# A change to a kernel

A Trainium2 kernel in Tile. Each change is traced through the code before it is run; then its result is given, and at the end why.

## The inputs

From the reference program:

~~~python
D_MODEL = 1024
BATCH = 1
SEQ = 512
DEPTH = 2
N_MEM = 256
HEAD_DIM = 64
MIX_WIDTH = D_MODEL
MEM_HEADS = 4
MEM_WIDTH = MEM_HEADS * HEAD_DIM
MAIN_WIDTH = MIX_WIDTH - MEM_WIDTH
SB_HEADS = MAIN_WIDTH // HEAD_DIM
CONV_WIDTH = 3
D_FF = -(-8 * D_MODEL // (3 * 256)) * 256
N_A_LAYERS = DEPTH // 2
N_B_LAYERS = DEPTH - N_A_LAYERS
BLOCK_Q = 128
EPS = 1e-6
kernel_name = "shortconv_stickbreaking_yoco_hybrid"
_drawn_inputs = setup_inputs
def setup_inputs(seed: int = 0) -> dict:
    key = jax.random.key(seed)
    ks = jax.random.split(key, 16)
    f32 = jnp.float32
    def nrm(k, shape, fan_in):
        return jax.random.normal(k, shape, f32) * (fan_in ** -0.5)
    def gain(k, shape):
        return jnp.ones(shape, f32) + 0.02 * jax.random.normal(k, shape, f32)
    x = jax.random.normal(ks[0], (BATCH, SEQ, D_MODEL), f32)
    mem = jax.random.normal(ks[1], (BATCH, N_MEM, D_MODEL), f32)
    return {
        "x": x,
        "mem": mem,
        "mix_norm": gain(ks[2], (DEPTH, D_MODEL)),
        "a_in": nrm(ks[3], (N_A_LAYERS, D_MODEL, 3 * MAIN_WIDTH + MEM_WIDTH), D_MODEL),
        "conv_w": nrm(ks[4], (N_A_LAYERS, CONV_WIDTH, MAIN_WIDTH), CONV_WIDTH),
        "b_in": nrm(ks[5], (N_B_LAYERS, D_MODEL, MAIN_WIDTH + MEM_WIDTH), D_MODEL),
        "kv_norm": gain(ks[6], (D_MODEL,)),
        "w_kv_shared": nrm(ks[7], (D_MODEL, 2 * MAIN_WIDTH), D_MODEL),
        "w_mem_kv": nrm(ks[8], (DEPTH, D_MODEL, 2 * MEM_WIDTH), D_MODEL),
        "w_o": nrm(ks[9], (DEPTH, MIX_WIDTH, D_MODEL), MIX_WIDTH),
        "ffn_norm": gain(ks[10], (DEPTH, D_MODEL)),
        "w_gate": nrm(ks[11], (DEPTH, D_MODEL, D_FF), D_MODEL),
        "w_up": nrm(ks[12], (DEPTH, D_MODEL, D_FF), D_MODEL),
        "w_down": nrm(ks[13], (DEPTH, D_FF, D_MODEL), D_FF),
        "mem_norm": gain(ks[14], (D_MODEL,)),
        "final_norm": gain(ks[15], (D_MODEL,)),
    }
def setup_inputs(seed=0):
    import zlib
    import numpy as np
    out = dict(_drawn_inputs(seed))
    spreads = {}
    factors = {'kv_norm': 19.279, 'ffn_norm': 3.429, 'mem_norm': 8.0, 'final_norm': 8.218}
    for name, (base, spread) in spreads.items():
        noise = np.random.default_rng([zlib.crc32(name.encode()), seed]).standard_normal(out[name].shape)
        drawn = base * np.exp(spread * noise) if base else spread * noise
        out[name] = __import__('jax').numpy.asarray(drawn.astype(out[name].dtype))
    for name, factor in factors.items():
        out[name] = (out[name] * factor).astype(out[name].dtype)
    return out
~~~

## The kernel

This version passes the check below.

~~~python
import heapq
from contextlib import ExitStack
import concourse.bass as bass
import concourse.tile as tile
from concourse import mybir
from concourse.masks import make_identity
from concourse._compat import with_exitstack
F32 = mybir.dt.float32
F32R = mybir.dt.float32r
BF16 = mybir.dt.bfloat16
AF = mybir.ActivationFunctionType
ALU = mybir.AluOpType
AX = mybir.AxisListType
P = 128
D = 1024
S = 512
NT = S // P
KT = D // P
M = 256
NM = M // P
HD = 64
MAIN = 768
MEMW = 256
PAIRS = MAIN // P
CONV = 3
EPS = 1e-6
SCALE = 0.125
A_B, A_U, A_Q, A_C = 0, MAIN, 2 * MAIN, 2 * MAIN + MEMW
HI, LO = 0, 1
A_BUFS = 25
W_BUFS = 9
RAW_BUFS = 2
T_BUFS = 9
BIG_BUFS = 2
FF_GROUPS = ((0, 4), (4, 8), (8, 11))
SEVEN = FF_GROUPS[:2]
TAIL = 3
WARM = 18
STICK_PACE = 4900
MEM_PACE = 12000, 10000
TURN_PACE = 600
LAG_OUT = 8000
LAG_OUT_LATE = 6000
LAG_DOWN = 8000
LAG_MEM = 6000
LAG_NEXT = 3000
LAG_SECOND = 3000
TURN_AFTER = 2
SUM_AFTER = 5
class Lanes:
    def __init__(self):
        self.now = 0
        self.heap = []
        self.n = 0
        self.live = set()
    def spawn(self, gen, after=0):
        self.n += 1
        self.live.add(gen)
        heapq.heappush(self.heap, (self.now + after, self.n, gen))
        return gen
    def step(self, gen):
        try:
            return next(gen)
        except StopIteration:
            self.live.discard(gen)
            return None
    def pump(self):
        while self.heap and self.heap[0][0] <= self.now:
            due, n, gen = heapq.heappop(self.heap)
            wait = self.step(gen)
            if wait is not None:
                heapq.heappush(self.heap, (max(due + wait, self.now - 2000), n, gen))
    def finish(self, *gens):
        for gen in gens:
            while gen in self.live:
                self.step(gen)
        self.heap = [e for e in self.heap if e[2] in self.live]
        heapq.heapify(self.heap)
    def until(self, gen, ready):
        while not ready():
            assert gen in self.live
            self.step(gen)
@with_exitstack
def trunk(ctx: ExitStack, tc: tile.TileContext, x, x_t, mem, by_partition, a_in, b_in,
          w_kv_shared, w_mem_kv, w_o, w_gate, w_up, w_down, final_norm, out):
    nc = tc.nc
    lanes = Lanes()
    const = ctx.enter_context(tc.tile_pool(name="const", bufs=1))
    wpool = ctx.enter_context(tc.tile_pool(name="wpool", bufs=2))
    apool = ctx.enter_context(tc.tile_pool(name="apool", bufs=A_BUFS))
    tpool = ctx.enter_context(tc.tile_pool(name="tpool", bufs=T_BUFS))
    small = ctx.enter_context(tc.tile_pool(name="small", bufs=8))
    ps = ctx.enter_context(tc.tile_pool(name="ps", bufs=4, space=bass.MemoryType.PSUM))
    def slot(shape, dtype, name):
        return apool.tile(shape, dtype, tag="a", name=name)
    def t2(shape, dtype, name):
        return tpool.tile(shape, dtype, tag="t2", name=name)
    def acc(name):
        return ps.tile([P, 512], F32, tag="acc", name=name, bufs=4)
    def att(name):
        return ps.tile([P, 512], F32, tag="att", name=name, bufs=4)
    def mm(dst, a, b, start, stop):
        nc.tensor.matmul(dst, a, b, start=start, stop=stop)
        n = 1
        for d in dst.shape[1:]:
            n *= d
        lanes.now += n
    def transpose(dst, src, idn):
        keep(nc.tensor.transpose(dst, src, idn))
        lanes.now += P
    ordered = [True]
    def keep(ins):
        if ordered[0]:
            tc.keep_in_program_order(ins)
    def hi_of(dst, src):
        keep(nc.scalar.activation(dst, src, AF.Copy))
    def lo_of(dst, src, hi):
        keep(nc.vector.tensor_tensor(dst, src, hi.bitcast(F32), ALU.subtract))
    nw = [0]
    def raw_tile(shape):
        nw[0] += 1
        return wpool.tile(shape, F32, tag="raw", name=f"raw{nw[0]}", bufs=RAW_BUFS)
    def big_tile(shape, dtype, name):
        return wpool.tile(shape, dtype, tag="big", name=name, bufs=BIG_BUFS)
    def split(raw, nk, n):
        nw[0] += 1
        h = wpool.tile([P, nk, n], F32R, tag="w", name=f"wh{nw[0]}", bufs=W_BUFS)
        l = wpool.tile([P, nk, n], F32R, tag="w", name=f"wl{nw[0]}", bufs=W_BUFS)
        hi_of(h, raw)
        lo_of(l, raw, h)
        return h, l
    def load_cols(w, c0, parts=1):
        raw = raw_tile([P, KT, 256])
        n = 256 // parts
        for i in range(parts):
            nc.sync.dma_start(raw[:, :, i * n:(i + 1) * n],
                              w[:, c0 + i * n:c0 + (i + 1) * n].rearrange("(k p) c -> p k c", p=P))
        return raw
    def cols(w, c0, raw=None):
        raw = load_cols(w, c0) if raw is None else raw
        return [lambda h=h: split(raw[:, :, h * P:(h + 1) * P], KT, P) for h in range(2)]
    def rows(w, pieces, c0, n):
        for i in range(0, len(pieces), 2):
            two = pieces[i:i + 2]
            nk = len(two[0])
            raw = raw_tile([P, 2 * nk, n])
            if len(two) == 2 and two[1][0] == two[0][-1] + 1:
                spans = [(0, two[0] + two[1])]
            else:
                spans = [(j * nk, kts) for j, kts in enumerate(two)]
            for at, kts in spans:
                nc.sync.dma_start(raw[:, at:at + len(kts), :],
                                  w[kts[0] * P:(kts[-1] + 1) * P, c0:c0 + n].rearrange("(k p) c -> p k c", p=P))
            for j, kts in enumerate(two):
                yield kts, split(raw[:, j * nk:j * nk + len(kts), :], len(kts), n)
    xt = [const.tile([P, D], F32, name=f"x{t}") for t in range(NT)]
    def load_x(t):
        nc.sync.dma_start(xt[t], x[0, t * P:(t + 1) * P, :])
    ident = const.tile([P, P], F32, name="ident")
    make_identity(nc, ident)
    minus_half = const.tile([P, 1], F32, name="minus_half")
    nc.gpsimd.memset(minus_half, -0.5)
    p_cols = const.tile([P, 66], F32, name="p_cols")
    nc.scalar.dma_start(p_cols, by_partition)
    g_mix = [p_cols[:, 0:8], p_cols[:, 8:16]]
    g_ffn = [p_cols[:, 16:24], p_cols[:, 24:32]]
    g_kv, cw, g_mem = p_cols[:, 32:40], p_cols[:, 40:58], p_cols[:, 58:66]
    first_x = [slot([P, 2, S], F32, f"xt{g}") for g in range(KT // 2)]
    first_w = [raw_tile([P, 4, 512]) for _ in range(2)]
    def first_of(k, n):
        return first_x[k // 2][:, k % 2:k % 2 + n, :], first_w[k // 4][:, k % 4:k % 4 + n, :]
    for k, n, queue in ((0, 1, nc.scalar), (1, 1, nc.scalar), (2, 2, nc.sync), (4, 2, nc.sync), (6, 2, nc.sync)):
        fx, fw = first_of(k, n)
        some = slice(k * P, (k + n) * P)
        nc.sync.dma_start(fx, x_t[some, :].rearrange("(k p) t -> p k t", p=P))
        queue.dma_start(fw, a_in[0, some, A_Q:A_Q + 512].rearrange("(k p) c -> p k c", p=P))
    for t in range(NT):
        load_x(t)
    warm = att("warm")
    for i in range(WARM):
        transpose(warm[:, i % 4 * P:(i % 4 + 1) * P], ident, ident)
    def load_table(func, after):
        nc.scalar.activation(small.tile([P, 1], F32, tag="table", name=f"table_{func}"), after, func)
    def sum_tile(name):
        return small.tile([P, 2], F32, tag="ss", name=f"ss_{name}")
    def square_sum(ss, xrow, hf, name, dve=False):
        row = xrow[:, hf * 512:(hf + 1) * 512]
        junk = tpool.tile([P, 512], BF16, tag="junk", name=f"junk_{name}{hf}", bufs=2)
        if dve:
            keep(nc.vector.scalar_tensor_tensor(junk, row, 1.0 / D, row, ALU.mult, ALU.mult,
                                                accum_out=ss[:, hf:hf + 1]))
        else:
            keep(nc.scalar.activation(junk, row, AF.Square, scale=1.0 / 32.0, accum_out=ss[:, hf:hf + 1]))
    def rstd_of(ss, name, r=None):
        m = small.tile([P, 1], F32, tag="ms", name=f"ms_{name}")
        keep(nc.vector.tensor_scalar(m, ss[:, 0:1], ss[:, 1:2], EPS, ALU.add, ALU.add))
        r = small.tile([P, 1], F32, tag="rstd", name=f"rstd_{name}") if r is None else r
        nc.gpsimd.tensor_tensor(r, m, minus_half, ALU.pow)
        return r
    class Feat:
        def __init__(self, name, width):
            self.per = 1024 // width
            self.name = name
            self.t = [[slot([P, self.per, width], F32R, f"{name}{hl}{g}")
                       for g in range(KT // self.per)] for hl in "hl"]
        def at(self, kt, hl, lo, hi):
            return self.t[hl][kt // self.per][:, kt % self.per, lo:hi]
    class Normed:
        def __init__(self, into, lag, paired=False):
            self.into, self.lag, self.paired = into, lag, paired
            self.name = into[0][0].name
            self.xn = {}
            self.chains = []
        def add(self, t, src, r):
            xn = slot([P, D], F32, f"xn_{self.name}{t}")
            keep(nc.vector.tensor_scalar(xn[:, 0:512], src[:, 0:512], r, None, ALU.mult))
            keep(nc.scalar.activation(xn[:, 512:D], src[:, 512:D], AF.Copy, scale=r))
            self.xn[t] = xn
            if t % 2:
                after = self.lag + (LAG_SECOND if t > 1 else 0)
                self.chains.append([lanes.spawn(g, after + i * LAG_NEXT)
                                    for i, g in enumerate(self.turn(t // 2))])
        def turn(self, tp):
            two = [self.xn.pop(2 * tp + u) for u in range(2)]
            banks = []
            def split(i, g):
                feat, gain = self.into[i]
                parts = []
                for j in range(2):
                    k = 2 * g + j
                    parts.append([feat.at(k, hl, tp * 256, (tp + 1) * 256) for hl in (HI, LO)]
                                 + [banks[g][:, j * 256:(j + 1) * 256], gain[:, k:k + 1]])
                for group in ([parts] if self.paired else [[p] for p in parts]):
                    for h, _, src, gc in group:
                        keep(nc.scalar.activation(h, src, AF.Copy, scale=gc))
                    for h, l, src, gc in group:
                        keep(nc.vector.scalar_tensor_tensor(l, src, gc, h.bitcast(F32), ALU.mult, ALU.subtract))
            def first():
                for g in range(KT // 2):
                    b = att(f"tr_{self.name}{tp}{g}")
                    banks.append(b)
                    for j in range(2):
                        for u in range(2):
                            transpose(b[:, (2 * j + u) * P:(2 * j + u + 1) * P],
                                      two[u][:, (2 * g + j) * P:(2 * g + j + 1) * P], ident)
                    split(0, g)
                    if g < KT // 2 - 1:
                        yield TURN_PACE
            def other(i):
                for g in range(KT // 2):
                    split(i, g)
                    yield TURN_PACE
            return [first()] + [other(i) for i in range(1, len(self.into))]
    def three(dst, a, b, first, last):
        mm(dst, a(HI), b(HI), first, False)
        mm(dst, a(HI), b(LO), False, False)
        mm(dst, a(LO), b(HI), False, last)
    def by_feature(dst, w, feat, lo, hi):
        for k in range(KT):
            three(dst, lambda hl: w[hl][:, k, :], lambda hl: feat.at(k, hl, lo, hi), k == 0, k == KT - 1)
            lanes.pump()
    class Opening:
        def __init__(self, make, first, second):
            self.make = make
            self.first, self.second = first, second
        def prepare(self):
            self.gets = self.first() + self.second()
            self.w = [get() for get in self.gets[:2]]
        def run(self, feat, chains):
            banks = []
            for s0, s1, need in ((0, 256, chains[0]), (256, 512, chains[1])):
                lanes.finish(need[0])
                for i in range(4):
                    if i == len(self.w):
                        self.w.append(self.gets[i]())
                    if i == len(banks):
                        banks.append(self.make(i))
                    by_feature(banks[i][:, s0:s1], self.w[i], feat, s0, s1)
            return banks
    def by_token(w, pieces, c0, n, lhs, ntok, name, done, tail=1):
        banks = [acc(f"{name}{t}") for t in range(ntok)]
        got = []
        nk = sum(len(p) for p in pieces)
        at = 0
        for i, (kts, wp) in enumerate(rows(w, pieces, c0, n)):
            got.append((at, kts, wp))
            at += len(kts)
            if i >= len(pieces) - tail and i != len(pieces) - 1:
                continue
            for t in range(ntok):
                for a, ks, (wh, wl) in got:
                    for j, k in enumerate(ks):
                        three(banks[t][:, :n], lambda hl: lhs(k, hl, t), lambda hl: (wh, wl)[hl][:, j, :],
                              a + j == 0, a + j == nk - 1)
                        lanes.pump()
                if i == len(pieces) - 1:
                    done(t, banks[t])
            got = []
    def normed(t, src, into, name, dve):
        ss = sum_tile(name)
        for hf in range(2):
            square_sum(ss, src, hf, name, dve[hf])
        into.add(t, src, rstd_of(ss, name))
    hmix = Feat("hmix0", S)
    wide = [[None] * (KT // 2) for _ in "hl"]
    def parts_x(k, lo_only=False):
        fx = first_of(k, 1)[0][:, 0, :]
        h, l, g = hmix.at(k, HI, 0, S), hmix.at(k, LO, 0, S), g_mix[0][:, k:k + 1]
        if k == 0 and not lo_only:
            keep(nc.vector.tensor_scalar(h, fx, g, None, ALU.mult))
        elif not lo_only:
            keep(nc.scalar.activation(h, fx, AF.Copy, scale=g))
        return lambda: keep(nc.vector.scalar_tensor_tensor(l, fx, g, h.bitcast(F32), ALU.mult, ALU.subtract))
    def parts_w(k, n):
        g = k // 2
        if k % 2 == 0:
            for hl in (HI, LO):
                wide[hl][g] = wpool.tile([P, 2, 512], F32R, tag="w", name=f"wf{'hl'[hl]}{g}", bufs=W_BUFS)
        h, l = [wide[hl][g][:, k % 2:k % 2 + n, :] for hl in (HI, LO)]
        fw = first_of(k, n)[1]
        hi_of(h, fw)
        lo_of(l, fw, h)
    banks = [acc(f"pa{i}") for i in range(4)]
    def first_mm(i, k, a, b):
        mm(banks[i], wide[a][k // 2][:, k % 2, i * P:(i + 1) * P], hmix.at(k, b, 0, S),
           (k, a, b) == (0, HI, HI), (k, a, b) == (KT - 1, HI, LO))
    for k in range(2):
        low = parts_x(k)
        parts_w(k, 1)
        low()
        for a, b in ((HI, HI), (LO, HI), (HI, LO)):
            for i in range(4):
                first_mm(i, k, a, b)
    for g in range(1, KT // 2):
        low = parts_x(2 * g)
        parts_w(2 * g, 2)
        low()
        parts_x(2 * g + 1)()
        if g == 1:
            for k in (2, 3):
                for a, b in ((HI, HI), (LO, HI), (HI, LO)):
                    for i in range(4):
                        first_mm(i, k, a, b)
    ordered[0] = False
    u_raw = load_cols(a_in[0], A_U)
    memt = [slot([P, D], F32, f"mem{m}") for m in range(NM)]
    for m in range(NM):
        nc.sync.dma_start(memt[m], mem[0, m * P:(m + 1) * P, :])
    rx = const.tile([P, NT], F32, name="rx")
    scales = big_tile([P, 4, S], F32, "scales")
    r_row, r2_row, r_all = (scales[:, i, :] for i in range(3))
    nc.gpsimd.memset(r_all, 1.0)
    ssx = [sum_tile(f"x{t}") for t in range(NT)]
    for t in range(NT):
        for hf in range(2):
            square_sum(ssx[t], xt[t], hf, f"x{t}", hf == 1)
        rstd_of(ssx[t], f"x{t}", rx[:, t:t + 1])
        part = r_all[:, t * P:(t + 1) * P]
        nc.vector.tensor_scalar(part, part, rx[:, t:t + 1], None, ALU.mult)
    for i in range(4):
        for k in range(KT // 2, KT):
            for a, b in ((HI, HI), (LO, HI), (HI, LO)):
                first_mm(i, k, a, b)
    row = att("tr_r")
    for t in range(NT):
        transpose(row[:, t * P:(t + 1) * P], r_all[:, t * P:(t + 1) * P], ident)
    nc.scalar.activation(r_row, row, AF.Copy)
    nc.scalar.activation(r2_row, row, AF.Square)
    memT = Feat("memT", M)
    nm = Normed([(memT, g_mem)], LAG_MEM)
    for m in range(NM):
        normed(m, memt[m], nm, f"m{m}", (False, False))
    def queries(b, name):
        q = slot([P, 2, S], F32R, name)
        for hh in range(2):
            r = hh * HD
            own, other = slice(r, r + HD), slice(HD - r, P - r)
            nc.scalar.activation(q[own, hh, :], b[own, :], AF.Copy, scale=SCALE)
            nc.vector.scalar_tensor_tensor(q[other, hh, :], b[own, :], SCALE, q[own, hh, :].bitcast(F32),
                                           ALU.mult, ALU.subtract)
        return q
    def keys(b, kd, kl):
        for hh in range(2):
            r = hh * HD
            own, other = slice(r, r + HD), slice(HD - r, P - r)
            hi_of(kd[own, hh, :], b[own, :])
            hi_of(kd[other, hh, :], b[own, :])
            lo_of(kl[own, hh, :], b[own, :], kd[own, hh, :])
    def scores_of(dst, q, hh, t, kd, kl):
        mm(dst, q[:, hh, t * P:(t + 1) * P], kd, True, False)
        mm(dst, q[:, hh, t * P:(t + 1) * P], kl, False, True)
    def zero_rows(kl):
        for hh in range(2):
            nc.gpsimd.memset(kl[HD - hh * HD:P - hh * HD, hh, :].bitcast(F32), 0.0)
    def mem_kv(layer):
        mk = []
        mv = slot([P, 2, 4, 2, HD], F32R, f"mv{layer}")
        w = w_mem_kv[layer]
        for c, get in enumerate(cols(w, 0)):
            b = acc(f"mk{layer}{c}")
            by_feature(b[:, :M], get(), memT, 0, M)
            k = slot([P, 4, M], F32R, f"mk{layer}{c}")
            zero_rows(k[:, 2:4, :])
            keys(b[:, :M], k[:, 0:2, :], k[:, 2:4, :])
            mk.append(k)
        def done(t, b):
            src = b[:, :MEMW].rearrange("p (h d) -> p h d", h=4)
            hi_of(mv[:, t, :, HI, :], src)
            lo_of(mv[:, t, :, LO, :], src, mv[:, t, :, HI, :])
        by_token(w, [[0, 1, 2, 3], [4, 5, 6, 7]], MEMW, MEMW,
                 lambda k, hl, t: memT.at(k, hl, t * P, (t + 1) * P), NM, f"mv{layer}", done)
        return mk, mv
    def stacked_pv(pv, r, yf, name):
        tmp = t2([P, S], F32, f"pv_{name}")
        nc.scalar.activation(tmp[r:r + HD, :], pv[HD:P, :], AF.Copy)
        nc.vector.tensor_tensor(yf[r:r + HD, :], pv[0:HD, :], tmp[r:r + HD, :], ALU.add)
    def split_y(yf, name):
        y = slot([P, 2, S], F32R, name)
        hi_of(y[:, HI, :], yf)
        lo_of(y[:, LO, :], yf, y[:, HI, :])
        return y
    def mem_attention(qs, layer, ys, pace):
        mk, mv = mkv[layer]
        prob, pT, yfs = {}, {}, {}
        def scores(head, tp):
            pair, nm = head // 2, f"{layer}{head}{tp}"
            sc = att(f"sc{nm}")
            for u in range(2):
                t = 2 * tp + u
                scores_of(sc[:, u * M:(u + 1) * M], qs[pair], head % 2, t, mk[pair][:, head % 2, :],
                          mk[pair][:, 2 + head % 2, :])
            sc3 = sc.rearrange("p (u m) -> p u m", u=2)
            mx = small.tile([P, 2], F32, tag="mx", name=f"mx{nm}")
            nc.vector.tensor_reduce(mx, sc3, axis=AX.X, op=ALU.max, negate=True)
            if layer == 0:
                nc.vector.tensor_tensor(mx, mx, rx[:, 2 * tp:2 * tp + 2], ALU.mult)
            pr = t2([P, 2, M], F32, f"pr{nm}")
            sm = small.tile([P, 2], F32, tag="sm", name=f"sm{nm}")
            for u in range(2):
                nc.scalar.activation(pr[:, u, :], sc3[:, u, :], AF.Exp, bias=mx[:, u:u + 1],
                                     scale=rx[:, 2 * tp + u:2 * tp + u + 1] if layer == 0 else 1.0,
                                     accum_out=sm[:, u:u + 1])
            rs = small.tile([P, 2], F32, tag="rs", name=f"rs{nm}")
            nc.vector.reciprocal(rs, sm)
            for u in range(2):
                nc.vector.tensor_scalar(pr[:, u, :], pr[:, u, :], rs[:, u:u + 1], None, ALU.mult)
            prob[head, tp] = pr
            if (head, tp) == (3, 1):
                load_table((AF.Silu, AF.Sigmoid)[layer], sm[:, 1:2])
        def turn(head, tp):
            nm = f"{layer}{head}{tp}"
            if tp == 0:
                pT[head] = [slot([P, NM, S], F32R, f"pT{hl}{nm}") for hl in "hl"]
            pr = prob.pop((head, tp))
            b = att(f"pt{nm}")
            b4 = b.rearrange("p (m u c) -> p m u c", m=NM, u=2)
            for m in range(NM):
                for u in range(2):
                    transpose(b4[:, m, u, :], pr[:, u, m * P:(m + 1) * P], ident)
            src = b.rearrange("p (m c) -> p m c", m=NM)
            dst = [p_[:, :, tp * 256:(tp + 1) * 256] for p_ in pT[head]]
            hi_of(dst[HI], src)
            lo_of(dst[LO], src, dst[HI])
        def weighted(head):
            pair, r, nm = head // 2, head % 2 * HD, f"{layer}{head}"
            if r == 0:
                yfs[pair] = t2([P, S], F32, f"ymf{layer}{pair}")
            pt = pT.pop(head)
            pv = att(f"pv{nm}")
            both = mv[:, :, head, :, :].rearrange("p m a d -> p m (a d)")
            mm(pv, both[:, 0, :], pt[HI][:, 0, :], True, False)
            for m in range(NM):
                mm(pv[0:HD, :], mv[:, m, head, HI, :], pt[LO][:, m, :], False, False)
            mm(pv, both[:, 1, :], pt[HI][:, 1, :], False, True)
            stacked_pv(pv, r, yfs[pair], nm)
            if r:
                ys.append(split_y(yfs.pop(pair), f"ym{layer}{pair}"))
        steps = [(head, tp) for head in range(4) for tp in range(2)]
        for n in range(len(steps) + 3):
            if n < len(steps):
                scores(*steps[n])
            if 0 <= n - 1 < len(steps):
                yield pace // 2
                turn(*steps[n - 1])
            if 0 <= n - 2 < len(steps) and steps[n - 2][1]:
                weighted(steps[n - 2][0])
            yield pace // 2
    ymain = [None] * PAIRS
    ym = []
    qma = [queries(banks[c], f"qm_a{c}") for c in range(2)]
    mkv = []
    for cc in range(3):
        cg, cus = [], []
        for c in range(2):
            f = 2 * cc + c
            if cc == 0:
                b = banks[2 + c]
            else:
                b = acc(f"cg{f}")
                if c == 0:
                    gets = cols(a_in[0], A_C + cc * 256)
                by_feature(b, gets[c](), hmix, 0, S)
            t = t2([P, S], F32, f"cgs{f}")
            nc.scalar.activation(t, b, AF.Copy)
            nc.gpsimd.tensor_tensor(t, t, r2_row, ALU.mult)
            cg.append(t)
        for c, get in enumerate(cols(a_in[0], A_U + cc * 256, None if cc else u_raw)):
            f = 2 * cc + c
            b = acc(f"u{f}")
            by_feature(b, get(), hmix, 0, S)
            cu = t2([P, S + CONV - 1], F32, f"cu{f}")
            nc.gpsimd.memset(cu[:, 0:CONV - 1], 0.0)
            nc.vector.tensor_tensor(cu[:, CONV - 1:], b, cg[c], ALU.mult)
            cv = cg[c]
            nc.vector.tensor_scalar(cv, cu[:, 0:S], cw[:, f:f + 1], None, ALU.mult)
            for k in range(1, CONV):
                nc.vector.scalar_tensor_tensor(cv, cu[:, k:k + S], cw[:, 6 * k + f:6 * k + f + 1], cv,
                                               ALU.mult, ALU.add)
            nc.gpsimd.tensor_tensor(cv, cv, r_row, ALU.mult)
        for c, get in enumerate(cols(a_in[0], A_B + cc * 256)):
            f = 2 * cc + c
            b = acc(f"bg{f}")
            by_feature(b, get(), hmix, 0, S)
            nc.vector.tensor_tensor(cg[c], b, cg[c], ALU.mult)
            ymain[f] = split_y(cg[c], f"ya{f}")
        if cc == 0:
            lanes.finish(*nm.chains[0])
            mkv.append(mem_kv(0))
            mat = lanes.spawn(mem_attention(qma, 0, ym, MEM_PACE[0]))
        if cc == 1:
            mkv.append(mem_kv(1))
    lanes.finish(mat)
    def residual(t, hf, b, ss, name):
        part = xt[t][:, hf * 512:(hf + 1) * 512]
        nc.vector.tensor_tensor(part, b, part, ALU.add)
        if ss is not None:
            square_sum(ss[t], xt[t], hf, f"{name}{t}")
    def sums(name):
        return [sum_tile(f"{name}{t}") for t in range(NT)]
    def ylhs(ys):
        return lambda k, hl, t: ys(k)[:, hl, t * P:(t + 1) * P]
    def out_proj(layer, ys, then):
        ss = sums(f"sso{layer}")
        for hf in range(2):
            def done(t, b):
                residual(t, hf, b, ss, f"o{layer}")
                if hf == 1:
                    then(t, rstd_of(ss[t], f"o{layer}{t}"))
            by_token(w_o[layer], [[6, 7], [0, 1], [2, 3], [4, 5]], hf * 512, 512, ylhs(ys), NT,
                     f"o{layer}{hf}", done, tail=TAIL if hf else 1)
    def out_proj_late(layer, ys, last, opening, then):
        for hf in range(2):
            by_token(w_o[layer], [[6, 7], [0, 1], [2, 3]], hf * 512, 512, ylhs(ys), NT,
                     f"o{layer}{hf}", lambda t, b: residual(t, hf, b, None, f"oa{layer}"))
        wp = [list(rows(w_o[layer], [[4, 5]], hf * 512, 512))[0][1] for hf in range(2)]
        last()
        opening.prepare()
        ss = sums(f"sso{layer}")
        for t in range(NT):
            for hf in range(2):
                b = acc(f"ol{layer}{t}{hf}")
                for j, k in enumerate((4, 5)):
                    three(b, lambda hl: ylhs(ys)(k, hl, t), lambda hl: wp[hf][hl][:, j, :], j == 0, j == 1)
                    lanes.pump()
                residual(t, hf, b, ss, f"ob{layer}")
            then(t, rstd_of(ss[t], f"o{layer}{t}"))
    def ffn_opening(layer):
        held = {}
        def first():
            held["g"], held["u"] = cols(w_gate[layer], 0), cols(w_up[layer], 0)
            return [held["g"][0], held["u"][0]]
        return Opening(lambda i: att(f"gu{layer}{i}"), first, lambda: [held["g"][1], held["u"][1]])
    def seven_lhs(even, odd, name):
        h0, h1 = slice(0, 256), slice(256, 512)
        sub = lambda dst, a, b: nc.vector.tensor_tensor(dst, a, b, ALU.subtract)
        diff = t2([P, S], F32, f"ns_{name}")
        n4 = t2([P, 256], F32, f"n4_{name}")
        sub(diff[:, h0], even[:, h1], odd[:, h1])
        sub(diff[:, h1], even[:, h0], even[:, h1])
        sub(even[:, h1], even[:, h0], diff[:, h0])
        sub(n4, odd[:, h0], even[:, h1])
        o, e, d = (split_y(v, f"{name}{n}") for v, n in ((odd, "o"), (even, "e"), (diff, "d")))
        n = slot([P, 2, 256], F32R, f"{name}n")
        hi_of(n[:, HI, :], n4)
        lo_of(n[:, LO, :], n4, n[:, HI, :])
        home = {"A11": (e, 0), "A12": (o, 0), "A22": (o, 1), "N1": (d, 0), "S3": (d, 1), "S2": (e, 1),
                "N4": (n, 0)}
        def at(operand, hl, t):
            y, hf = home[operand]
            return y[:, hl, hf * 256 + t * P:hf * 256 + (t + 1) * P]
        return at
    def seven_products(w, g0, lhs, name):
        n = len(lhs)
        rows4 = w[2 * g0 * P:2 * (g0 + n) * P, :].rearrange("(c two p) n -> p c two n", two=2, p=P)
        def block(i, j):
            return rows4[:, :, i, j * 512:(j + 1) * 512]
        def load(raw, first, second=None):
            tc.keep_in_program_order(nc.sync.dma_start(raw, block(*first)))
            if second is not None:
                tc.keep_in_program_order(nc.gpsimd.dma_start(raw, block(*second), accum_op=ALU.add))
            return raw
        def product(make, operand, raw):
            banks = [make(f"{operand}_{name}{t}") for t in range(2)]
            for c in range(0, n, 2):
                wp = split(raw[:, c:c + 2, :], 2, 512)
                for j in range(2):
                    for t in range(2):
                        three(banks[t], lambda hl: lhs[c + j](operand, hl, t), lambda hl: wp[hl][:, j, :],
                              c + j == 0, c + j == n - 1)
                        lanes.pump()
            return banks
        def copies(banks):
            held = [t2([P, S], F32, f"v_{name}{t}") for t in range(2)]
            for t in range(2):
                nc.scalar.activation(held[t], banks[t], AF.Copy)
            return held
        def plus(dst, raw):
            for c in range(0, n, 2):
                nc.vector.tensor_tensor(dst[:, c:c + 2, :], dst[:, c:c + 2, :], raw[:, c:c + 2, :], ALU.add)
        def onto(t, hf, v, op=ALU.add):
            part = xt[t][:, hf * 512:(hf + 1) * 512]
            nc.vector.tensor_tensor(part, part, v, op)
        shape = [P, n, 512]
        r1 = load(big_tile(shape, F32, f"b11_{name}"), (0, 0))
        r2 = load(big_tile(shape, F32, f"t1_{name}"), (0, 0), (0, 1))
        r3 = load(raw_tile(shape), (0, 1), (1, 1))
        v = copies(product(acc, "A11", r1))
        for t in range(2):
            onto(t, 0, v[t])
        u = copies(product(acc, "N1", r2))
        b3 = product(att, "S3", r3)
        plus(r1, r3)
        b2 = product(att, "S2", r1)
        w = [t2([P, S], F32, f"w_{name}{t}") for t in range(2)]
        for t in range(2):
            nc.vector.tensor_tensor(v[t], b2[t], v[t], ALU.subtract)
            nc.vector.tensor_tensor(w[t], b3[t], v[t], ALU.subtract)
        r4 = load(big_tile(shape, F32, f"b21_{name}"), (1, 0))
        b = product(acc, "A12", r4)
        for t in range(2):
            onto(t, 0, b[t])
        r5 = load(raw_tile(shape), (1, 1))
        plus(r1, r4)
        b = product(acc, "N4", r5)
        for t in range(2):
            onto(t, 1, b[t])
        b = product(att, "A22", r1)
        for t in range(2):
            onto(2 + t, 0, b[t])
        left = []
        for t in range(2):
            left += [lambda t=t: onto(t, 1, v[t])]
        for t in range(2):
            left += [lambda t=t: onto(t, 1, u[t]), lambda t=t: onto(2 + t, 1, u[t])]
        for t in range(2):
            left += [lambda t=t: onto(2 + t, 0, w[t]), lambda t=t: onto(2 + t, 1, w[t], ALU.subtract)]
        return left
    def ffn(layer, h, chains, opening, then, half=lambda t, hf: None):
        ss = sums(f"ssf{layer}")
        pending = []
        for g0, g1 in FF_GROUPS:
            hid = {}
            seven = (g0, g1) in SEVEN
            for c in range(g0, g1):
                if c == 0:
                    banks = opening.run(h, chains)
                else:
                    gg = cols(w_gate[layer], c * 256)
                    uu = cols(w_up[layer], c * 256)
                for i in range(2):
                    f = 2 * c + i
                    if c == 0:
                        bg, bu = banks[2 * i:2 * i + 2]
                    else:
                        bg, bu = att(f"g{layer}{f}"), att(f"u{layer}{f}")
                        wg, wu = gg[i](), uu[i]()
                        by_feature(bg, wg, h, 0, S)
                        by_feature(bu, wu, h, 0, S)
                    sg = t2([P, S], F32, f"sg{layer}{f}")
                    nc.scalar.activation(sg, bg, AF.Silu)
                    nc.vector.tensor_tensor(sg, sg, bu, ALU.mult)
                    for add in pending[:3]:
                        add()
                    del pending[:3]
                    if not seven:
                        hid[f] = split_y(sg, f"hid{layer}{f}")
                    elif i == 0:
                        even = sg
                    else:
                        hid[c] = seven_lhs(even, sg, f"hid{layer}{c}")
            if seven:
                pending += seven_products(w_down[layer], g0, [hid[c] for c in range(g0, g1)], f"d{layer}{g0}")
                continue
            last = g1 == 11
            for hf in range(2):
                def done(t, b):
                    residual(t, hf, b, ss if last else None, f"f{layer}{g0}")
                    if last:
                        half(t, hf)
                    if last and hf == 1:
                        then(t, rstd_of(ss[t], f"f{layer}{t}"))
                by_token(w_down[layer], [[2 * c, 2 * c + 1] for c in range(g0, g1)], hf * 512, 512,
                         ylhs(lambda k: hid[k]), NT, f"d{layer}{g0}{hf}", done, tail=TAIL if last and hf else 1)
    def ys(k):
        return ymain[k] if k < PAIRS else ym[k - PAIRS]
    h = Feat("hffn0", S)
    nh = Normed([(h, g_ffn[0])], LAG_OUT)
    opening = ffn_opening(0)
    def to_ffn(t, r):
        nh.add(t, xt[t], r)
        if t == 1:
            opening.prepare()
    out_proj(0, ys, to_ffn)
    hq = Feat("hmix1", S)
    hkv = Feat("hkv", S)
    nq = Normed([(hq, g_mix[1]), (hkv, g_kv)], LAG_DOWN)
    def both_norms(t, r):
        nq.add(t, xt[t], r)
        if t == 1:
            first.prepare()
    first = Opening(lambda i: acc(f"pb{i}"), lambda: cols(b_in[0], MAIN), lambda: cols(b_in[0], 0))
    ffn(0, h, nh.chains, opening, both_norms)
    key_lo = []
    for i in range(BIG_BUFS):
        two = big_tile([P, 2, 2, S], F32R, f"kl{i}")
        key_lo += [two[:, j] for j in range(2)]
    for kl in key_lo:
        zero_rows(kl)
    qs = [None] * PAIRS
    ks = [None] * PAIRS
    vs = {}
    ymain = [None] * PAIRS
    ym = []
    def values(g4):
        def done(t, b):
            if t % 2 == 0:
                vs[g4, t // 2] = slot([P, 2, 4, 2, HD], F32R, f"v{g4}{t}")
            dst = vs[g4, t // 2][:, t % 2]
            src = b[:, :256].rearrange("p (h d) -> p h d", d=HD)
            hi_of(dst[:, :, HI, :], src)
            lo_of(dst[:, :, LO, :], src, dst[:, :, HI, :])
        by_token(w_kv_shared, [[0, 1, 2, 3], [4, 5, 6, 7]], MAIN + g4 * 256, 256,
                 lambda k, hl, t: hkv.at(k, hl, t * P, (t + 1) * P), NT, f"v{g4}", done)
    def value(t, head, both):
        v = vs[head // 4, t // 2][:, t % 2, head % 4]
        return v.rearrange("p a d -> p (a d)") if both else v[:, HI, :]
    def causal(block, fill):
        nc.gpsimd.affine_select(out=block, in_=block, pattern=[[-1, P]], compare_op=ALU.is_gt,
                                fill=fill, base=0, channel_multiplier=1)
    def stick(pace):
        weight, aT, pvs, yfs = {}, {}, {}, {}
        def weigh(p, hh, i):
            q, (kd, kl) = qs[p], ks[p]
            n, nm = (i + 1) * P, f"{p}{hh}{i}"
            z = att(f"z{nm}")[:, :n]
            scores_of(z, q, hh, i, kd[:, hh, :n], kl[:, hh, :n])
            sn = t2([P, S], F32, f"sn{nm}")
            sp = t2([P, S], F32, f"sp{nm}")
            nc.scalar.activation(sn[:, :n], z, AF.Sigmoid, scale=-1.0)
            causal(sn[:, i * P:n], 1.0)
            nc.scalar.activation(sp[:, :n], z, AF.Sigmoid)
            causal(sp[:, i * P:n], 0.0)
            back = sn[:, 1:n][:, ::-1]
            nc.vector.tensor_tensor_scan(back, back, back, 1.0, ALU.mult, ALU.bypass)
            nc.vector.tensor_tensor(sp[:, :n - 1], sp[:, :n - 1], sn[:, 1:n], ALU.mult)
            weight[p, hh, i] = sp
            if (p, hh, i) == (PAIRS - 1, 1, NT - 1):
                load_table(AF.Silu, sp[:, n - 1:n])
        def turn(p, hh, i):
            n, u, nm = (i + 1) * P, i % 2, f"{p}{hh}{i}"
            if u == 0:
                aT[p, hh, i // 2] = [slot([P, 4, 256], F32R, f"aT{hl}{nm}") for hl in "hl"]
            sp = weight.pop((p, hh, i))
            b = att(f"at{nm}")
            for j in range(i + 1):
                transpose(b[:, j * P:(j + 1) * P], sp[:, j * P:(j + 1) * P], ident)
            src = b[:, :n].rearrange("p (j c) -> p j c", j=i + 1)
            dst = [a[:, 0:i + 1, u * P:(u + 1) * P] for a in aT[p, hh, i // 2]]
            hi_of(dst[HI], src)
            lo_of(dst[LO], src, dst[HI])
        def weighted(p, hh, ip):
            head, r = 2 * p + hh, hh * HD
            if ip == 0:
                pvs[head] = att(f"av{head}")
                if hh == 0:
                    yfs[p] = t2([P, S], F32, f"ysf{p}")
            pv, a = pvs[head], aT.pop((p, hh, ip))
            top = 2 * ip + 1
            for part, j in [(HI, 0)] + [(LO, j) for j in range(top + 1)] + [(HI, j) for j in range(1, top + 1)]:
                s0 = P if j == top else 0
                mm(pv[0:P if part == HI else HD, ip * 256 + s0:(ip + 1) * 256], value(j, head, part == HI),
                   a[part][:, j, s0:256], part == HI and j == 0, part == HI and j == top)
            if ip == 1:
                stacked_pv(pvs.pop(head), r, yfs[p], f"s{head}")
                if hh == 1:
                    ymain[p] = split_y(yfs.pop(p), f"ys{p}")
        steps = [(p, hh, i) for p in range(PAIRS) for hh in range(2) for i in range(NT)]
        N = len(steps)
        for n in range(N + SUM_AFTER):
            if n < N:
                while ks[steps[n][0]] is None:
                    yield 1000
                weigh(*steps[n])
            if 0 <= n - TURN_AFTER < N:
                turn(*steps[n - TURN_AFTER])
            if 0 <= n - SUM_AFTER < N and steps[n - SUM_AFTER][2] % 2:
                p, hh, i = steps[n - SUM_AFTER]
                weighted(p, hh, i // 2)
            yield int(pace * (steps[min(n, N - 1)][2] + 1) / 2.5)
    banks = first.run(hq, nq.chains)
    for chain in nq.chains:
        lanes.finish(*chain)
    mat = lanes.spawn(mem_attention([queries(banks[c], f"qm_b{c}") for c in range(2)], 1, ym, MEM_PACE[1]))
    for p in range(2):
        qs[p] = queries(banks[2 + p], f"q{p}")
    for c2 in range(1, 3):
        for c, get in enumerate(cols(b_in[0], c2 * 256)):
            b = acc(f"q{c2}{c}")
            by_feature(b, get(), hq, 0, S)
            qs[2 * c2 + c] = queries(b, f"q{2 * c2 + c}")
    for c2 in range(3):
        values(c2)
        if c2 == 0:
            lanes.finish(mat)
        for c, get in enumerate(cols(w_kv_shared, c2 * 256)):
            b = acc(f"k{c2}{c}")
            by_feature(b, get(), hkv, 0, S)
            p = 2 * c2 + c
            kd = slot([P, 2, S], F32R, f"kd{p}")
            kl = key_lo[p % len(key_lo)]
            keys(b, kd, kl)
            ks[p] = kd, kl
            if p == 1:
                sticks = lanes.spawn(stick(STICK_PACE))
    def ys_late(k):
        if k < PAIRS:
            lanes.until(sticks, lambda: ymain[k] is not None)
        return ys(k)
    h = Feat("hffn1", S)
    nh = Normed([(h, g_ffn[1])], LAG_OUT_LATE)
    opening = ffn_opening(1)
    out_proj_late(1, ys_late, lambda: lanes.finish(sticks), opening,
                  lambda t, r: nh.add(t, xt[t], r))
    g_final = slot([P, D], F32, "g_final")
    nc.sync.dma_start(g_final, final_norm.partition_broadcast(P))
    xg = {}
    def gained(t, hf):
        if hf == 0:
            xg[t] = slot([P, D], F32, f"out{t}")
        c = slice(hf * 512, (hf + 1) * 512)
        nc.vector.tensor_tensor(xg[t][:, c], xt[t][:, c], g_final[:, c], ALU.mult)
    def finish(t, r):
        o = xg[t]
        nc.vector.tensor_scalar(o[:, 512:D], o[:, 512:D], r, None, ALU.mult)
        nc.scalar.activation(o[:, 0:512], o[:, 0:512], AF.Copy, scale=r)
        for c in (slice(512, D), slice(0, 512)):
            nc.sync.dma_start(out[0, t * P:(t + 1) * P, c], o[:, c])
    ffn(1, h, nh.chains, opening, finish, gained)
def laid_out(inputs):
    import numpy as np
    a = inputs["a_in"]
    b, c, u, q = (a[:, :, i * MAIN:(i + 1) * MAIN] for i in range(4))
    tiles = [inputs["mix_norm"], inputs["ffn_norm"], inputs["kv_norm"], inputs["conv_w"], inputs["mem_norm"]]
    return {
        "x": inputs["x"], "x_t": inputs["x"][0].T, "mem": inputs["mem"],
        "by_partition": np.concatenate([t.reshape(-1, P) for t in tiles]).T,
        "a_in": np.concatenate([b, u, q, c], axis=2), "b_in": inputs["b_in"],
        "w_kv_shared": inputs["w_kv_shared"], "w_mem_kv": inputs["w_mem_kv"], "w_o": inputs["w_o"],
        "w_gate": inputs["w_gate"], "w_up": inputs["w_up"], "w_down": inputs["w_down"],
        "final_norm": inputs["final_norm"],
    }
def kernel(**inputs):
    import numpy as _np
    import concourse.bacc as _bacc
    import concourse.tile as _tile
    from concourse import mybir as _mybir
    from concourse.bass_utils import run_bass_kernel_spmd as _run
    nc = _bacc.Bacc("TRN2", target_bir_lowering=False, num_devices=1)
    arrays, args = {}, []
    for name, a in laid_out({k: _np.asarray(v) for k, v in inputs.items()}).items():
        a = _np.ascontiguousarray(a)
        arrays[f"in_{name}_dram"] = a
        args.append(nc.dram_tensor(f"in_{name}_dram", a.shape, _mybir.dt.from_np(a.dtype),
                                   kind="ExternalInput").ap())
    args.append(nc.dram_tensor("out_0_dram", (1, S, D), F32, kind="ExternalOutput").ap())
    with _tile.TileContext(nc) as tc:
        trunk(tc, *args)
    r = _run(nc, [arrays], core_ids=[0])
    return r.results[0]["out_0_dram"]
~~~

## The check

Each version is built for the chip and then run in the instruction-level simulator with its race detector on. The run must end, and the outputs must be finite and agree with the reference within bounds. A version can fail by a data race, a semaphore race, a deadlock, NaN or inf, wrong values, a read of memory that it has not written, or a refusal by the build. The simulator fills memory that was never written with NaN and refuses most reads of bytes that still belong to an earlier tile. Tile gives a tile its slot at its first write; tiles of one tag take their slots in the order in which the code first writes them, while other ready work may be reordered; a deadlock over slots is found when the kernel is built.

## Change 1, to the kernel above

~~~diff
--- before.py
+++ after.py
@@ -341,7 +341,6 @@
                 for a, b in ((HI, HI), (LO, HI), (HI, LO)):
                     for i in range(4):
                         first_mm(i, k, a, b)
-    ordered[0] = False
     u_raw = load_cols(a_in[0], A_U)
     memt = [slot([P, D], F32, f"mem{m}") for m in range(NM)]
     for m in range(NM):
@@ -350,35 +349,52 @@
     scales = big_tile([P, 4, S], F32, "scales")
     r_row, r2_row, r_all = (scales[:, i, :] for i in range(3))
     nc.gpsimd.memset(r_all, 1.0)
+    def ones_times(part, r):
+        keep(nc.vector.tensor_scalar(part, part, r, None, ALU.mult))
     ssx = [sum_tile(f"x{t}") for t in range(NT)]
     for t in range(NT):
         for hf in range(2):
             square_sum(ssx[t], xt[t], hf, f"x{t}", hf == 1)
         rstd_of(ssx[t], f"x{t}", rx[:, t:t + 1])
-        part = r_all[:, t * P:(t + 1) * P]
-        nc.vector.tensor_scalar(part, part, rx[:, t:t + 1], None, ALU.mult)
-    for i in range(4):
-        for k in range(KT // 2, KT):
-            for a, b in ((HI, HI), (LO, HI), (HI, LO)):
-                first_mm(i, k, a, b)
-    row = att("tr_r")
     for t in range(NT):
-        transpose(row[:, t * P:(t + 1) * P], r_all[:, t * P:(t + 1) * P], ident)
-    nc.scalar.activation(r_row, row, AF.Copy)
-    nc.scalar.activation(r2_row, row, AF.Square)
-    memT = Feat("memT", M)
-    nm = Normed([(memT, g_mem)], LAG_MEM)
-    for m in range(NM):
-        normed(m, memt[m], nm, f"m{m}", (False, False))
+        ones_times(r_all[:, t * P:(t + 1) * P], rx[:, t:t + 1])
     def queries(b, name):
         q = slot([P, 2, S], F32R, name)
         for hh in range(2):
             r = hh * HD
             own, other = slice(r, r + HD), slice(HD - r, P - r)
-            nc.scalar.activation(q[own, hh, :], b[own, :], AF.Copy, scale=SCALE)
-            nc.vector.scalar_tensor_tensor(q[other, hh, :], b[own, :], SCALE, q[own, hh, :].bitcast(F32),
-                                           ALU.mult, ALU.subtract)
+            keep(nc.scalar.activation(q[own, hh, :], b[own, :], AF.Copy, scale=SCALE))
+            keep(nc.vector.scalar_tensor_tensor(q[other, hh, :], b[own, :], SCALE, q[own, hh, :].bitcast(F32),
+                                                ALU.mult, ALU.subtract))
         return q
+    def gate(b, f):
+        t = t2([P, S], F32, f"cgs{f}")
+        keep(nc.scalar.activation(t, b, AF.Copy))
+        nc.gpsimd.tensor_tensor(t, t, r2_row, ALU.mult)
+        return t
+    qma, first_cg = [], []
+    u_gets = cols(a_in[0], A_U, u_raw)
+    row = att("tr_r")
+    for i in range(4):
+        for k in range(KT // 2, KT):
+            for a, b in ((HI, HI), (LO, HI), (HI, LO)):
+                first_mm(i, k, a, b)
+        if i < 2:
+            qma.append(queries(banks[i], f"qm_a{i}"))
+            continue
+        if i == 2:
+            u_first = u_gets[0]()
+        else:
+            for t in range(NT):
+                transpose(row[:, t * P:(t + 1) * P], r_all[:, t * P:(t + 1) * P], ident)
+            keep(nc.scalar.activation(r_row, row, AF.Copy))
+            keep(nc.scalar.activation(r2_row, row, AF.Square))
+        first_cg.append(gate(banks[i], i - 2))
+    memT = Feat("memT", M)
+    nm = Normed([(memT, g_mem)], LAG_MEM)
+    for m in range(NM):
+        normed(m, memt[m], nm, f"m{m}", (False, False))
+    ordered[0] = False
     def keys(b, kd, kl):
         for hh in range(2):
             r = hh * HD
@@ -487,24 +503,20 @@
             yield pace // 2
     ymain = [None] * PAIRS
     ym = []
-    qma = [queries(banks[c], f"qm_a{c}") for c in range(2)]
     mkv = []
     for cc in range(3):
         cg, cus = [], []
         for c in range(2):
             f = 2 * cc + c
             if cc == 0:
-                b = banks[2 + c]
-            else:
-                b = acc(f"cg{f}")
-                if c == 0:
-                    gets = cols(a_in[0], A_C + cc * 256)
-                by_feature(b, gets[c](), hmix, 0, S)
-            t = t2([P, S], F32, f"cgs{f}")
-            nc.scalar.activation(t, b, AF.Copy)
-            nc.gpsimd.tensor_tensor(t, t, r2_row, ALU.mult)
-            cg.append(t)
-        for c, get in enumerate(cols(a_in[0], A_U + cc * 256, None if cc else u_raw)):
+                cg.append(first_cg[c])
+                continue
+            b = acc(f"cg{f}")
+            if c == 0:
+                gets = cols(a_in[0], A_C + cc * 256)
+            by_feature(b, gets[c](), hmix, 0, S)
+            cg.append(gate(b, f))
+        for c, get in enumerate(cols(a_in[0], A_U + cc * 256) if cc else [lambda: u_first, u_gets[1]]):
             f = 2 * cc + c
             b = acc(f"u{f}")
             by_feature(b, get(), hmix, 0, S)
~~~

### Trace

1. The diff, hunk by hunk.
   - Hunk 1 drops `ordered[0] = False` after the opening loop, so `keep` stays active for longer.
   - Hunk 2a adds `ones_times` and moves the four scalings of `r_all` after all the square sums. It touches `scales[:, 2, :]` and `rx`.
   - Hunk 2b moves `queries` up with `keep` around both instructions. It touches tag "a" and banks `pa0`, `pa1`.
   - Hunk 2c adds `gate(b, f)`: a copy on ScalarE and a GpSimd multiply by `r2_row`, tag "t2".
   - Hunk 2d rebuilds the `for i in range(4)` loop. It now holds the second-half matmuls, the two queries, the split `u_first`, the row transposes, the two writes of `r_row` and `r2_row`, and the two gates.
   - Hunk 2e moves `memT` and `normed` after that loop and sets `ordered[0] = False` after them.
   - Hunk 3 drops the late `qma`, takes `first_cg[c]` at `cc == 0`, and takes `[lambda: u_first, u_gets[1]]` as the getters.

2. Hunk 1, kept order against slots. Could a kept ScalarE or VectorE instruction stand ahead of one that it needs? Kept order follows the text, so a cycle needs an instruction waiting on a slot whose release is later in the text.
   - Tag "raw" has `RAW_BUFS = 2`, both taken by `first_w`. `u_raw` is the third tile and takes the slot of `first_w[0]`, last read by `parts_w(2, 2)`, which is earlier in the text.
   - Tag "w" has 9 buffers, and `wide` holds 8 of them (four groups, hi and lo). `u_first` needs two: its high half is number 9, and its low half takes the slot of `wide[LO][0]`. That tile's last readers are the `k = 0, 1` matmuls of the opening loop, earlier in the text. The split at `i == 2` therefore does not wait on the `i == 3` matmuls.
   - `u_gets[1]` runs later and takes the slots of `wide[HI][0]` and `wide[LO][1]`, last read by matmuls of `k = 0..3`, also earlier.
   No cycle over slots appears here.

3. Tag "a" has 25 slots. First writes in the text are `first_x` 4, `hmix` 8, `memt` 2, `q` 2, `xn` 2 and later `memT` 4. That is 22 even with no release, so moving `q` ahead of `xn` takes no slot from a tile that is needed.

4. Hunk 2a, `ones_times`. Who writes `rx[:, t:t+1]` before the scaling reads it? `rstd_of(ssx[t], f"x{t}", rx[:, t:t + 1])` does, in the loop just before, and `nc.gpsimd.memset(r_all, 1.0)` writes the ones. The four 128-column pieces are all scaled once. This closes.

5. Hunk 2d, run by hand.
   - Trip `i = 0`: 4 values of `k` by 3 pairs, 12 matmuls into `pa0`, the last with `(k, a, b) == (7, HI, LO)` as stop. Then `queries(banks[0], ...)` and `continue`.
   - Trip `i = 1`: the same with `pa1`.
   - Trip `i = 2`: 12 matmuls into `pa2`. The branch `if i == 2:` runs only `u_first = u_gets[0]()`. Then `first_cg.append(gate(banks[i], i - 2))` runs with `f = 0`.
   - Trip `i = 3`: 12 matmuls into `pa3`. The `else` branch does four transposes into `row`, then `keep(nc.scalar.activation(r_row, row, AF.Copy))` and `keep(nc.scalar.activation(r2_row, row, AF.Square))`. Then `gate(banks[3], 1)`.

6. The question from trip 2: `gate` contains `nc.gpsimd.tensor_tensor(t, t, r2_row, ALU.mult)`. Who has written `r2_row` by then? `r2_row` is `scales[:, 1, :]`, 512 fp32 values per partition. Writers of `scales` in the text before trip 2 are `memset(r_all, 1.0)` and the four `ones_times`, all on `scales[:, 2, :]`. The only write of index 1 is the Square activation in the `else` branch, first reached at `i == 3`. So the GpSimd multiply of `cgs0` is traced before the only writer of its second operand.

7. Could dependency tracking put the writer first anyway? Dependencies follow the order in which instructions are traced. The read has no earlier writer of those bytes to wait for, and the later Square becomes a write after a read, so it must wait for that multiply. Hence no schedule turns the order round; the read comes before the write every time.

8. Could those bytes hold something harmless? `scales` is the first tile of tag "big", so no earlier tile filled its slot. The tile has a slot already from the `r_all` write, but index 1 was never written. The bytes are never-written memory, which the simulator fills with NaN. In the version before, the two activations stood ahead of every `cgs` multiply, so this is new.

9. How far it would spread: `cgs0` becomes `cg[0]`, multiplies `b` into `cu0`, goes through the convolution into `ymain[0]` and then `out_proj`, so every output row would be affected. The first event is the multiply itself, which reads unwritten bytes.

10. The remaining places, briefly. `gate(banks[3], 1)` follows both writes, so `cgs1` reads a valid `r2_row`. `r_row` is read only later, in the convolution at `cc == 0`. `row` is the second "att" tile after `warm`, with four buffers, and no lane pumps between, so it has a free bank; its transposes read `r_all` after `ones_times`. In `gate`, the GpSimd operands are `t` and `r2_row`, both SBUF, and PSUM is read only by the ScalarE copy, which the Trainium skill (PSUM — Partial Sum Buffer) requires, since GpSimd cannot touch PSUM. The `queries` instructions have one PSUM input each. `lambda: u_first` and `u_gets[1]` give the two column halves in order.

11. Weighing. Slots, banks and operand rules close. One fault is certain on every schedule: the `f = 0` gate reads `scales[:, 1, :]` one trip before its only write. It is met at that GpSimd multiply as a read of never-written memory. NaN in the output is the consequence, and it is the second most likely label. The forecast is a failure by reading unwritten memory.

Verdict before the run: it reads memory that it has not written, or goes out of bounds (chance of passing: 2 in 100).

### Result

The version read memory that it had not written, or went out of bounds.

~~~text
RuntimeError: Attempt to read data for sbuf tensor scales_226 (id: 39) accessed memory that's uninitialized
~~~

## Trying a fix

Step 8 found this fault: `scales_226` is tile `scales`, and the unwritten bytes are `r2_row`, read by `gate` at `i == 2`. The test `if i == 2:` leaves its writer to trip 3. Exchanging the two branches supplies `r2_row` first and keeps both pieces of work inside the loop.

~~~diff
--- before.py
+++ after.py
@@ -383,5 +383,5 @@
             qma.append(queries(banks[i], f"qm_a{i}"))
             continue
-        if i == 2:
+        if i == 3:
             u_first = u_gets[0]()
         else:
~~~

Trip 2 now transposes `r_all`, writes `r_row` and `r2_row`, then calls `gate` for `pa2`; trip 3 splits `u_first`, then gates `pa3`. Both multiplies follow the Square. The "w" tiles still reuse a slot whose readers are earlier in the text, and `row` holds the second of four "att" buffers. What remains is a hidden fault in the longer kept order across engines, which looks unlikely because every kept instruction needs only earlier ones. Chance of passing: 92 in 100.

The patched version passed the check.

The run confirms that the patched version passes in the simulator; it was not run on a chip. The patch cures the fault: the Square is now traced before both gates. It gives up the split of `u_first` in trip 2, ahead of the fourth bank's matmuls, and puts the row transposes there instead. Moving the transposes and both row activations ahead of `for i in range(4):`, after the line `row = att("tr_r")`, with `u_first` left at `i == 2`, would also put the Square before both gates; that form was not run.

## Why change 1 failed

The deciding rule is Tile's and is not printed in the kernel: Tile builds dependencies in traced order, so a write traced after a read can only wait for that read, never precede it. In the passing kernel the Square stood before every such multiply. A chip would be harmed as well (not run): the code would scale `cgs0` by whatever bytes lie there instead of the squared factors.

The trace in hindsight. The forecast was right. Steps 6 and 7 decided it. The tag counts hold on recount: 8 `wide` tiles, and 4 + 8 + 2 + 2 + 2 + 4 = 22 in tag "a".

Step 10 is false in "`r_row` is read only later, in the convolution at `cc == 0`": the multiply by `r_row` runs for `cc` 0, 1 and 2; its first read is at `cc == 0`. The conclusion is unharmed.

The patched version keeps the moved `queries` and the longer kept order, and its pass shows that they build and run together in the simulator. It splits `u_first` at `i == 3`. The spread to the output in step 9 is not run, since the failing run stopped at the read.

To carry over. When a change moves a helper call into a loop whose branches also produce the helper's operands, list for each trip which operand bytes have already been written in program order, counting rows the helper captures from the enclosing scope.
